# A change to a kernel

A Trainium2 kernel in Tile. Each change is traced through the code before it is run; then its result is given, and at the end why.

## The inputs

From the reference program:

~~~python
D_MODEL = 1024
BATCH = 1
SEQ = 256
DEPTH = 2
GRID_W = 64
CTX_LEN = 256
EPS = 1e-6
N_MOD = 6
S5_WIDTH = D_MODEL // 4
S5_GROUP = 16
S5_GROUPS = S5_WIDTH // S5_GROUP
S5_STATE = 64
S5_DT_MIN = 1e-3
S5_DT_MAX = 1e-1
RET_HEADS = 4
RET_WIDTH = 3 * D_MODEL // 8
RET_DV = RET_WIDTH // RET_HEADS
RET_DK = RET_DV // 2
RET_CHUNK = 128
ROPE_BASE = 10000.0
GLA_HEADS = 4
GLA_WIDTH = 3 * D_MODEL // 8
GLA_DV = GLA_WIDTH // GLA_HEADS
GLA_DK = GLA_DV // 2
GLA_RANK = 16
GLA_TAU = 16.0
GLA_CHUNK = 64
FFN_HIDDEN = -(-8 * D_MODEL // (3 * 256)) * 256
IN_SIZES = (S5_WIDTH,
            RET_HEADS * RET_DK, RET_HEADS * RET_DK, RET_WIDTH, RET_WIDTH,
            GLA_HEADS * GLA_DK, GLA_HEADS * GLA_DK, GLA_WIDTH, GLA_WIDTH, GLA_RANK, GLA_RANK,
            D_MODEL, D_MODEL, D_MODEL)
IN_DIM = sum(IN_SIZES)
kernel_name = 'hybrid_s5_retnet_gla_prefix_dit'
_first_inputs = setup_inputs
_narrow_inputs = setup_inputs
~~~

The reference program's inputs, by name, type and shape:

~~~text
x: float32 [1, 256, 1024]
c: float32 [1, 1024]
ctx: float32 [1, 256, 1024]
c_ctx: float32 [1024]
w_mod: float32 [2, 1024, 6144]
b_mod: float32 [2, 6144]
norm_mix: float32 [2, 1024]
norm_ffn: float32 [2, 1024]
w_in: float32 [2, 1024, 5664]
s5_lam_re: float32 [2, 2, 16, 64]
s5_lam_im: float32 [2, 2, 16, 64]
s5_log_dt: float32 [2, 2, 16]
s5_b_re: float32 [2, 16, 64, 16]
s5_b_im: float32 [2, 16, 64, 16]
s5_c_re: float32 [2, 16, 16, 64]
s5_c_im: float32 [2, 16, 16, 64]
s5_d: float32 [2, 256]
s5_glu_w: float32 [2, 256, 256]
s5_glu_b: float32 [2, 256]
ret_log_decay: float32 [2, 2, 4]
ret_gn: float32 [2, 384]
gla_gate_w: float32 [2, 2, 16, 192]
gla_gate_b: float32 [2, 2, 192]
gla_norm: float32 [2, 384]
w_br_s5: float32 [2, 256, 1024]
w_br_ret: float32 [2, 384, 1024]
w_br_gla: float32 [2, 384, 1024]
w_out: float32 [2, 1024, 1024]
w_ffn_in: float32 [2, 1024, 5632]
w_ffn_out: float32 [2, 2816, 1024]
norm_final: float32 [1024]
~~~

## The kernel

This version passes the check below. Parts that the changes do not touch are left out, as marked.

~~~python
import math
from contextlib import ExitStack, contextmanager
import numpy as np
import concourse.bass as bass
import concourse.tile as tile
from concourse import mybir
from concourse._compat import with_exitstack
F32 = mybir.dt.float32
F32R = mybir.dt.float32r
U8 = mybir.dt.uint8
AF = mybir.ActivationFunctionType
ALU = mybir.AluOpType
AX = mybir.AxisListType
PSUM = bass.MemoryType.PSUM
DRAM = bass.MemoryType.DRAM
D = 1024
KD = 8
CTX = 256
SEQ = 256
T = 512
DEPTH = 2
EPS = 1e-6
DK = 48
DV = 96
FH = 2816
KF = FH // 128
C_RQ, C_RK, C_RV, C_RG = 256, 448, 640, 1024
C_GQ, C_GK, C_GV, C_GG = 1408, 1600, 1792, 2176
C_Z, C_GATE = 2560, 2592
W_AHEAD = 20000
ON_VECTOR = ((0, 4), (0, 5), (1, 2), (1, 3), (1, 4), (1, 5))
N_ARENA = 20992
N_ZONE = 5632
PI_LO = 3.1415925
RND = 12582912.0
# ... lines 36 to 39 left out
GELU_A = 0.044715
GELU_S = math.sqrt(2.0 / math.pi)
QK_SCALE = DK ** -0.5
CI_ID, CI_E, CI_M, CI_P = 0, 128, 160, 224
CI_J, CI_COS, CI_SIN, CI_D, CI_SM = 224, 352, 608, 864, 1376
CI_W = 1888
# ... lines 46 to 55 left out
    nf = DK // 4
# ... lines 57 to 83 left out
    def __init__(self, arena, off, n, ap):
        self.arena, self.off, self.n, self.ap = arena, off, n, ap
class Arena:
    U = 64
    def __init__(self, ap, n):
        self.ap = ap
        self.clock = 0
        self.spare = None
        self.stamp = [0] * (n // self.U)
    def new(self, *shape, top=False):
        n = math.prod(shape)
        m = -(-n // self.U)
        best = None
        run = 0
        for e, s in enumerate(self.stamp):
            run = 0 if s is None else run + 1
            if run >= m:
                a = e - m + 1
                key = -a if top else max(self.stamp[a:e + 1])
                if best is None or key < best[0]:
                    best = (key, a)
        if not best:
            assert self.spare, (shape, self.map())
            return self.spare.new(*shape)
        a = best[1]
        self.stamp[a:a + m] = [None] * m
        off = a * self.U
        ap = self.ap[:, off:off + n]
        if len(shape) == 2:
            ap = ap.rearrange("p (a b) -> p a b", b=shape[1])
        elif len(shape) == 3:
            ap = ap.rearrange("p (a b c) -> p a b c", b=shape[1], c=shape[2])
        return Obj(self, a, m, ap)
    def map(self):
        return "".join("#" if s is None else "." for s in self.stamp)
    def drop(self, o):
        self.clock += 1
        assert all(s is None for s in self.stamp[o.off:o.off + o.n])
        self.stamp[o.off:o.off + o.n] = [self.clock] * o.n
class Hybrid:
    def __init__(self, ctx, tc, i, out):
        self.tc, self.nc = tc, tc.nc
        nc = self.nc
        self.V, self.S, self.P, self.G = nc.vector, nc.scalar, nc.tensor, nc.gpsimd
        self.i, self.out = i, out
        pool = lambda name, bufs, **k: ctx.enter_context(tc.tile_pool(name=name, bufs=bufs, **k))
# ... lines 130 to 137 left out
        self.sd = pool("sd", 1, space=PSUM)
        self.dram = pool("dram", 1, space=DRAM)
        self.cst = self.cpool.tile([128, CI_P], F32, name="cst")
        self.msk = self.cpool.tile([128, 256], U8, name="msk")
        self.par = self.cpool.tile([128, 128], F32, name="par")
        self.sil = self.cpool.tile([128, KD, 32], F32, name="sil")
        self.mod = self.cpool.tile([128, DEPTH, 4, KD, 2], F32, name="mod")
        self.mh = self.cpool.tile([128, 16], F32, name="mh")
        self.one = self.cpool.tile([128, 32], F32, name="one")
        self.hp = self.cpool.tile([128, 1], F32, name="hp")
        self.lgb = self.cpool.tile([128, DEPTH, 3, 8], F32, name="lgb")
        self.scl = self.cpool.tile([128, DEPTH, 8], F32, name="scl")
        self.unit = self.cpool.tile([128, 2, 32], F32, name="unit")
        self.rho8 = self.cpool.tile([128, 32], F32, name="rho8")
        self.arena = Arena(self.cpool.tile([128, N_ARENA], F32, name="arena"), N_ARENA)
        self.zone = Arena(self.cpool.tile([128, N_ZONE], F32, name="zone"), N_ZONE)
        self.where = self.arena
        self.rb = self.cpool.tile([128, 5, 2, KD, 128], F32R, name="rb")
# ... lines 156 to 158 left out
        self.xt = [None] * 4
# ... lines 160 to 169 left out
    def prio(self, delta):
        self.tc.cur_priority += delta
        self.delta += delta
        yield
        self.delta -= delta
        self.tc.cur_priority -= delta
    def nm(self, s):
        self.n += 1
        return f"{s}_{self.n}"
    def new(self, *shape, **k):
        return self.where.new(*shape, **k)
    @contextmanager
    def inside(self, arena):
        old, self.where = self.where, arena
        yield
        self.where = old
    def const(self, c0, n):
        o = self.new(n)
        self.q["misc"].dma_start(out=o.ap, in_=self.i["cst"][:, c0:c0 + n])
        return o
    def drop(self, *objs):
        for o in objs:
            o.arena.drop(o)
    def x_in(self, t):
        o = self.new(D, top=True)
        src = self.i["ctx" if t < 2 else "x"][0]
        self.q["x"].dma_start(out=o.ap, in_=src[128 * (t % 2):128 * (t % 2) + 128])
        return o
    def bank(self, pool=None):
        pool = pool or self.mx
        return pool.tile([128, 512], F32, tag="b", name=self.nm("b"))
    def act(self, out, in_, f, scale=1.0, bias=0.0):
        self.S.activation(out, in_, f, bias=bias, scale=scale)
    def tt(self, out, a, b, op):
        self.V.tensor_tensor(out=out, in0=a, in1=b, op=op)
    def stt(self, out, a, s, b, op0, op1):
        self.V.scalar_tensor_tensor(out=out, in0=a, scalar=s, in1=b, op0=op0, op1=op1)
    def ts(self, out, a, s1, s2, op0, op1=None):
        if op1 is None:
            self.V.tensor_scalar(out, a, s1, None, op0=op0)
        else:
            self.V.tensor_scalar(out, a, s1, s2, op0=op0, op1=op1)
    def mm_(self, out, l, r, start, stop, **k):
        self.P.matmul(out, l, r, start=start, stop=stop, **k)
    def mm3(self, out, w, h, start, stop):
        (wh, wl), (hh, hl) = w, h
        self.mm_(out, wh, hh, start, False)
        self.mm_(out, wh, hl, False, False)
        self.mm_(out, wl, hh, False, stop)
    def transpose(self, out, in_):
        k = in_.shape[0]
        self.P.transpose(out, in_, self.ident[:k, :k])
    def raw(self):
        return self.wraw.tile([128, 1024], F32, tag="raw", name=self.nm("raw"))
    def hilo(self):
        a = self.whl.tile([128, 1024], F32R, tag="hi", name=self.nm("hi"))
        b = self.whl.tile([128, 1024], F32R, tag="lo", name=self.nm("lo"))
        return a, b
    def split(self, hi, lo, src):
        self.act(hi, src, AF.Copy)
        self.tt(lo, src, hi.bitcast(F32), ALU.subtract)
    def wload(self, parts, shape):
        with self.prio(-W_AHEAD - self.delta):
            r = self.raw()
            n = math.prod(shape)
            v = r[:, :n].rearrange("p (a b) -> p a b", b=shape[1])
            for sl, src in parts(v):
                self.q["w"].dma_start(out=sl, in_=src)
            hi, lo = self.hilo()
            self.split(hi[:, :n], lo[:, :n], r[:, :n])
        return (hi[:, :n].rearrange("p (a b) -> p a b", b=shape[1]),
                lo[:, :n].rearrange("p (a b) -> p a b", b=shape[1]))
    def wcols(self, src, c0, n=128):
        return self.wload(lambda v: [(v, src[:, c0:c0 + n].rearrange("(k p) c -> p k c", p=128))],
                          (src.shape[0] // 128, n))
    def load_params(self):
        nc, i = self.nc, self.i
        va = self.new(128)
        nc.vector.memset(va.ap, 0.0)
        self.q["par0"].dma_start(out=va.ap[0:8], in_=i["c_ctx"].rearrange("(k p) -> k p", p=128))
        self.q["par0"].dma_start(out=va.ap[8:16], in_=i["c"][0].rearrange("(k p) -> k p", p=128))
        self.q["par0"].dma_start(out=va.ap[16:24], in_=i["norm_mix"][0].rearrange("(k p) -> k p", p=128))
        self.q["par0"].dma_start(out=self.cst, in_=i["cst"][:, 0:CI_P])
        nc.vector.memset(self.one, 1.0)
        nc.vector.memset(self.unit, 0.0)
        for x in range(2):
            nc.vector.memset(self.unit[:, x, x:x + 1], 1.0)
        nc.vector.memset(self.mh, -0.5)
        nc.vector.memset(self.hp, math.pi / 2)
        nc.vector.memset(self.sil, 0.0)
        b = self.bank()
        self.transpose(b[:, :128], va.ap)
        ct = self.new(16)
        th = self.new(16)
        nc.vector.tensor_copy(self.par[:, 0:8], b[:, 16:24])
        nc.vector.tensor_copy(ct.ap, b[:, 0:16])
        self.act(th.ap, ct.ap, AF.Tanh, scale=0.5)
        self.stt(ct.ap, th.ap, 1.0, ct.ap, ALU.add, ALU.mult)
        self.ts(self.sil[:, :, 0:2].rearrange("p k s -> p s k"),
                ct.ap.rearrange("p (s k) -> p s k", k=8), 0.5, None, ALU.mult)
        self.drop(va, ct, th)
# ... lines 271 to 278 left out
        rows = lambda ap: ap.rearrange("(k p) -> k p", p=128)
# ... lines 280 to 299 left out
    def mod_vec(self, l, m, gds):
        nc, i = self.nc, self.i
        b = self.bank(self.sd)[:, :256]
        ring = lambda: self.wmod.tile([128, D], F32, tag="wm", name=self.nm("wm"))
        c0 = D * m
# ... lines 305 to 334 left out
        rows = self.new(256)
# ... lines 336 to 357 left out
    def weave(order, **gens):
        while gens:
            for c in order:
                if c in gens:
                    try:
                        next(gens[c])
                    except StopIteration:
                        del gens[c]
    def aside(self, name, gen):
        self.side.append((name, gen))
    def asides(self, names):
        for c in names:
            if c == "p":
                self.aside("prep1", self.s5_prep(1, self.s5d[1]))
            else:
                l, m = (0, int(c)) if c.isdigit() else (1, "abcdef".index(c))
                self.aside(f"mod{l}{m}", self.mod_vec(l, m, self.gd[l]))
    def tick(self):
        if self.side:
            with self.inside(self.zone):
                try:
                    next(self.side[0][1])
                except StopIteration:
                    self.side.pop(0)
    def need(self, name):
        while any(n == name for n, _ in self.side):
            self.tick()
# ... lines 385 to 403 left out
        rows = self.new(128)
# ... lines 405 to 429 left out
    def gate_rows(self, gd):
        g = self.new(2, D, top=True)
        self.q["gd"].dma_start(out=g.ap, in_=gd.partition_broadcast(128))
        return g
    def rstd(self, x):
        junk = self.new(D)
        st = self.small.tile([128, 4], F32, tag="st", name=self.nm("st"))
        for nh in range(2):
            cs = slice(512 * nh, 512 * nh + 512)
            self.S.activation(junk.ap[:, cs], x[:, cs], AF.Square, scale=1.0 / 32, accum_out=st[:, nh:nh + 1])
        self.drop(junk)
        self.ts(st[:, 2:3], st[:, 0:1], st[:, 1:2], EPS, ALU.add, ALU.add)
        self.G.tensor_tensor(out=st[:, 3:4], in0=st[:, 2:3], in1=self.mh[:, 0:1], op=ALU.pow)
        return st[:, 3:4]
    def xscale(self, x, where=None):
        rs = self.rstd(x)
        xs = (where or self.arena).new(D)
        self.ts(xs.ap, x, rs, None, ALU.mult)
        return xs
# ... lines 449 to 469 left out
    def hmov(self, k, t0, t1):
        return tuple(self.rb[:, 1 + t0:1 + t1, x, k] for x in range(2))
    def proj(self, w, t0):
        b = self.bank(self.mm)[:, :128 * (4 - t0)]
        n = w[0].shape[1]
        for k in range(n):
            self.mm3(b, (w[0][:, k], w[1][:, k]), self.hmov(k, t0, 4), k == 0, k == n - 1)
        return b
# ... lines 478 to 480 left out
        rows = slice(256 * c, 256 * c + 256)
# ... lines 482 to 499 left out
    def pack_mms(self, banks, w, c, a=0, e=4, xs=range(4)):
        for x in xs:
            for k in range(2):
                kk = 2 * c + k
                self.mm3(banks[x][:, 128 * a:128 * e], (w[0][:, k, x], w[1][:, k, x]), self.hmov(kk, a, e),
                         kk == 0, kk == KD - 1)
    def pack_ctx_u(self, bank, w, c):
        for k in range(2):
            kk = 2 * c + k
            self.mm3(bank[0:64, 0:256], (w[0][:, k], w[1][:, k]), self.hmov(kk, 0, 2), kk == 0, kk == KD - 1)
    def pack_out(self, pk, banks, u_dr, res=None, lean=False):
        res = res or [self.new(T) for _ in range(4)]
        ups = [self.new(T) for _ in range(2)] if len(res) == 4 else res[4:]
# ... lines 513 to 535 left out
        banks = [self.bank(self.mm) for _ in range(4)]
# ... lines 537 to 543 left out
        return self.pack_out(0, banks, u_dr, lean=True)
    def pack(self, l, pk, u_dr, res=None):
        banks = [self.bank(self.mm) for _ in range(4)]
# ... lines 547 to 559 left out
        return self.pack_out(pk, banks, u_dr, res, lean=l > 0)
    def tokproj(self, l, cols, t0):
        ntot = sum(n for _, n in cols)
        w = self.i["w_in"][l]
        banks = [self.bank(self.mm) for _ in range(t0, 4)]
        for kk in range(4):
            def parts(v):
                o, res = 0, []
                for c, n in cols:
                    res.append((v[:, :, o:o + n], w[256 * kk:256 * kk + 256, c:c + n].rearrange("(k p) c -> p k c", p=128)))
                    o += n
                return res
            wt = self.wload(parts, (2, ntot))
            for t in range(t0, 4):
                for k in range(2):
                    kq = 2 * kk + k
                    hh, hl = self.rb[:, 1 + t, 0, kq], self.rb[:, 1 + t, 1, kq]
                    o = banks[t - t0][:, :ntot]
                    self.mm_(o, hh, wt[0][:, k], kq == 0, False)
                    self.mm_(o, hh, wt[1][:, k], False, False)
                    self.mm_(o, hl, wt[0][:, k], False, kq == KD - 1)
            self.tick()
        return banks
    def gla_v(self, l):
        banks = self.tokproj(l, [(C_GV, 384), (C_Z, 32)], 0)
        v, z = self.new(4, 384), self.new(4, 128)
        for t in range(4):
            self.act(v.ap[:, t], banks[t][:, :384], AF.Copy)
            self.nc.vector.tensor_copy(z.ap[:, t].rearrange("p (r c) -> p r c", c=32),
                                       banks[t][:, None, 384:416].to_broadcast([128, 4, 32]))
        b = self.bank()
        for t in range(4):
            self.transpose(b[:, 128 * t:128 * t + 128], z.ap[:, t])
        zt = self.new(T)
        self.act(zt.ap, b, AF.Copy)
        self.drop(z)
        return v, zt
    def gla_pair(self, l, p, q, k, v, zt, o, t0, gw, sm):
        nc = self.nc
        ql = 128 * t0
        qt, kt, st = [], [], []
        par = self.par[:, 32 * l:32 * l + 32]
        zb = [self.bank() for _ in range(2)]
        for d in range(2):
            rs = slice(32 * (2 * p + d), 32 * (2 * p + d) + 32)
            self.mm_(zb[d], gw.ap[rs], zt.ap[rs], True, True, tile_position=(rs.start, 0))
        for d in range(2):
            b = zb[d]
# ... lines 608 to 620 left out
            ebl = self.small.tile([128, 8], F32, tag="ebl", name=self.nm("ebl"))
# ... lines 622 to 650 left out
            S = self.new(8, 96)
# ... lines 652 to 662 left out
            st.append((S, order[0]))
            yield
        rows = [slice(64 * hq, 64 * hq + DK) for hq in range(2)]
        nt = 4 - t0
        for d in range(2):
            pb = [self.bank() for _ in range(2)]
            for t in range(nt):
                ts_ = slice(128 * t, 128 * t + 128)
                for hq in range(2):
                    self.mm_(pb[hq][:, ts_], kt[d].ap[rows[hq], ts_], qt[d].ap[rows[hq], ts_], True, True)
            for hq in range(2):
                nc.vector.copy_predicated(self.attb[2 * d + hq].ap[:, :nt],
                                          self.msk[:, None, 128 * d:128 * d + 128].to_broadcast([128, nt, 128]),
                                          pb[hq][:, :128 * nt].rearrange("p (t c) -> p t c", c=128))
        yield
        ob = [self.bank() for _ in range(2)]
        jobs = []
        for hq in range(2):
            hd = 2 * p + hq
            for t in range(nt):
                for d in range(2):
                    jobs.append((hq, ob[hq][:, 96 * t:96 * t + 96], self.attb[2 * d + hq].ap[:, t],
                                 v.ap[:, t0 + t, 96 * hd:96 * hd + 96]))
        for t in range(nt):
            for d in range(2):
                for hq in range(2):
                    for s in range(2):
                        n = 2 * (t0 + t) + s
                        if n != st[d][1]:
                            c0 = 64 * (n - 2 * t0)
                            jobs.append((hq, ob[hq][64 * s:64 * s + 64, 96 * t:96 * t + 96],
                                         qt[d].ap[rows[hq], c0:c0 + 64], st[d][0].ap[rows[hq], n]))
        ends = [[x for x, j in enumerate(jobs) if j[0] == hq] for hq in range(2)]
        for x, (hq, a, l_, r_) in enumerate(jobs):
            self.mm_(a, l_, r_, x == ends[hq][0], x == ends[hq][-1], skip_group_check=True)
        for hq in range(2):
            hd = 2 * p + hq
            self.act(o.ap[:, :, 96 * hd:96 * hd + 96], ob[hq][:, :96 * nt].rearrange("p (t c) -> p t c", c=96), AF.Copy)
        yield
        for x in qt + kt + [s[0] for s in st]:
            self.drop(x)
    def gla_setup(self, l):
        nc, i = self.nc, self.i
        self.attb = [self.new(2 if l else 4, 128) for _ in range(4)]
        for a in self.attb:
            nc.gpsimd.memset(a.ap, 0.0)
        gw = self.new(128)
        nc.gpsimd.memset(gw.ap, 0.0)
        for d in range(2):
            for q in range(2):
                r0 = 32 * (2 * q + d) + 16 * d
                self.q["misc"].dma_start(
                    out=gw.ap[r0:r0 + 16].rearrange("r (h c) -> r h c", c=64)[:, :, :DK],
                    in_=i["gla_gate_w"][l, d][:, 96 * q:96 * q + 96].rearrange("r (h c) -> r h c", c=DK))
        return gw, self.const(CI_SM, 512)
    def gla(self, l, qk, v, zt, o, t0, setup):
        gw, sm = setup
        for p in range(2):
            yield from self.gla_pair(l, p, qk[2 * p], qk[2 * p + 1], v, zt, o, t0, gw, sm)
            self.drop(qk[2 * p], qk[2 * p + 1])
        self.drop(v, zt, gw, sm, *self.attb)
    def ret_v(self, l, v):
        banks = self.tokproj(l, [(C_RV, 384)], 0)
        for t in range(4):
            self.act(v.ap[:, t], banks[t][:, :384], AF.Copy)
        return v
    def ret_masks(self, l, h, dm):
        f, b = h, 4 + h
        mm, mn, t = self.new(512), self.new(512), self.new(512)
        self.ts(mm.ap, dm, 0.0, self.lgb[:, l, 0, f:f + 1], ALU.max, ALU.mult)
        self.ts(t.ap, dm, 0.0, self.lgb[:, l, 1, b:b + 1], ALU.min, ALU.mult)
        self.tt(mm.ap, mm.ap, t.ap, ALU.add)
        self.act(mm.ap, mm.ap, AF.Exp)
        self.stt(mm.ap, dm, 0.0, mm.ap, ALU.is_equal, ALU.add)
        self.act(mn.ap, dm, AF.Exp, scale=self.lgb[:, l, 0, f:f + 1], bias=self.lgb[:, l, 2, f:f + 1])
        self.act(t.ap, dm, AF.Exp, scale=self.lgb[:, l, 1, b:b + 1], bias=self.lgb[:, l, 2, b:b + 1])
        self.tt(mn.ap, mn.ap, t.ap, ALU.add)
        self.drop(t)
        return mm, mn
    def ret(self, l, qk, v, o, t0):
        jcs = self.const(CI_J, 640)
        dmo = self.const(CI_D, 512)
# ... lines 745 to 754 left out
        self.drop(jcs)
        yield
        for pr in range(2):
            q, k = qk[2 * pr], qk[2 * pr + 1]
            hds = (2 * pr, 2 * pr + 1)
            masks = [self.ret_masks(l, hd, dmo.ap) for hd in hds]
            yield
            kinds = [] if t0 else [(0, 0, 0)]
            kinds += [(256, 0, 1), (256, 2, 0)]
            att = [{}, {}]
            for q0, s0, mi in kinds:
                bs = [self.bank() for _ in range(2)]
                for s in range(2):
                    for x in range(2):
                        rs = slice(64 * x, 64 * x + DK)
                        self.mm_(bs[x][:, 256 * s:256 * s + 256], k.ap[rs, 128 * (s0 + s):128 * (s0 + s) + 128],
                                 q.ap[rs, q0:q0 + 256], True, True)
                for x in range(2):
                    a = self.new(512) if q0 == 0 else masks[x][mi]
                    self.stt(a.ap, bs[x], QK_SCALE, masks[x][mi].ap, ALU.mult, ALU.mult)
                    att[x][q0, s0] = a
            yield
            for x, hd in enumerate(hds):
                ob = self.bank()
                for t in range(t0, 4):
                    q0 = 256 * (t // 2)
                    srcs = [(0, 0), (0, 1)] if t < 2 else [(0, 0), (0, 1), (2, 0), (2, 1)]
                    for n, (s0, s) in enumerate(srcs):
                        c0 = 256 * s + 128 * (t % 2)
                        self.mm_(ob[:, 96 * (t - t0):96 * (t - t0) + 96], att[x][q0, s0].ap[:, c0:c0 + 128],
                                 v.ap[:, s0 + s, 96 * hd:96 * hd + 96], n == 0, n == len(srcs) - 1)
                self.act(o.ap[:, :, 96 * hd:96 * hd + 96], ob[:, :96 * (4 - t0)].rearrange("p (t c) -> p t c", c=96),
                         AF.Copy)
                self.drop(*att[x].values())
            yield
        self.drop(v, dmo, *qk)
    def swish(self, l, col, t0):
        banks = self.tokproj(l, [(col, 384)], t0)
        dr = self.dram.tile([128, 4 - t0, 384], F32, name=self.nm("sw"))
        for t in range(4 - t0):
            g = self.gst.tile([128, 512], F32, tag="gs", name=self.nm("gs"))[:, :384]
            self.act(g, banks[t][:, :384], AF.Tanh, scale=0.5)
            self.stt(g, g, 1.0, banks[t][:, :384], ALU.add, ALU.mult)
            self.q["sst"].dma_start(out=dr[:, t], in_=g)
        return dr
    def head_norm(self, l, o, g_dr, center, gain, y, t0):
        nt = 4 - t0
        g = self.new(nt, 384)
        self.q["sld"].dma_start(out=g.ap, in_=g_dr)
        for h0 in range(0, nt, 2):
            ov = o.ap[:, h0:h0 + 2].rearrange("p t (h c) -> p (t h) c", c=96)
            gv = g.ap[:, h0:h0 + 2].rearrange("p t (h c) -> p (t h) c", c=96)
            st = self.small.tile([128, 2, 8], F32, tag="hn", name=self.nm("hn"))
# ... lines 808 to 827 left out
    def reduce_turn(self, x, n):
        k = self.new(*x.shape[1:])
        self.ts(k.ap, x, INV2PI, RND, ALU.mult, ALU.add)
        self.ts(k.ap, k.ap, RND, None, ALU.subtract)
        for c in (CW1, CW2, CW3):
            f = (lambda a: a) if len(x.shape) <= 3 else (lambda a: a.rearrange("p a b c -> p (a b) c"))
            self.stt(f(x), f(k.ap), -c, f(x), ALU.mult, ALU.add)
        self.ts(x, x, PI_LO, -PI_LO, ALU.min, ALU.max)
        self.drop(k)
    def cis(self, th, c, s):
        self.act(c, th, AF.Abs)
        self.act(s, th, AF.Sin)
        self.act(c, c, AF.Sin, scale=-1.0, bias=self.hp)
    def s5_tables(self):
        nc, i = self.nc, self.i
        rows = self.new(128)
# ... lines 844 to 864 left out
        th, mg, cs = self.new(ne, 32, top=True), self.new(ne, 32), self.new(ne, 32, top=True)
# ... lines 866 to 874 left out
        pr, pi = cs, th
# ... lines 876 to 896 left out
        self.s5t = (pr, pi, ph, f)
    def cmul(self, outr, outi, ar, ai, br, bi, neg_im=False):
        t = self.new(*outr.shape[1:])
        fl = lambda a: a.rearrange("p a b c -> p (a b c)") if len(a.shape) == 4 else a
        self.tt(outr, ar, br, ALU.mult)
        self.tt(t.ap, ai, bi, ALU.mult)
        self.tt(outr, outr, t.ap, ALU.subtract)
        self.tt(outi, ar, bi, ALU.mult)
        self.tt(t.ap, ai, br, ALU.mult)
        if neg_im:
            self.stt(fl(outi), fl(t.ap), -1.0, fl(outi), ALU.mult, ALU.subtract)
        else:
            self.tt(outi, outi, t.ap, ALU.add)
        self.drop(t)
    def s5_rot(self, l, d):
        pr, pi, ph, f = self.s5t
        rot = d["rot"] = self.dram.tile([128, 2, 16, 64], F32, name=self.nm("rot"))
# ... lines 914 to 924 left out
    def s5_prep(self, l, d):
        nc, i = self.nc, self.i
        pr, pi, ph, f = self.s5t
        ls = slice(16 * l, 16 * l + 16)
        for name, shape in (("wb", [128, 2, 16, 128]), ("wc", [128, 2, 16, 128]), ("k", [16, 32, 240])):
            d[name] = self.dram.tile(shape, F32, name=self.nm(name))
        braw, ct = self.new(2, 16, 16), self.new(2, 16, 16)
# ... lines 932 to 947 left out
        cneg = self.new(16, 16)
        self.act(cneg.ap, ct.ap[:, 1], AF.Copy, scale=-1.0)
        self.drop(*crs)
        bb = self.new(2, 17, 16)
# ... lines 952 to 956 left out
        for qd in range(4):
# ... lines 958 to 975 left out
            self.q["pwc"].dma_start(out=d["wc"][:, :, gs], in_=w.ap)
            kb = self.new(15, 16)
            parts = ((slice(0, 64), slice(8, 15), slice(0, 112), self.bank(self.sd)),
                     (slice(64, 128), slice(0, 7), slice(16, 128), self.bank()))
            for x in range(2):
                for q in range(4):
                    g = 4 * qd + q
                    for rows, lags, cols, b in parts:
                        self.mm_(b[32 * q:32 * q + 32, :112], bb.ap[rows, x, g:g + 2].rearrange("p g c -> p (g c)"),
                                 w.ap[rows, x, q, cols], x == 0, x == 1, tile_position=(rows.start, 32 * q))
            for rows, lags, cols, b in parts:
                self.act(kb.ap[:, lags], b[:, :112].rearrange("p (l c) -> p l c", c=16), AF.Copy)
            b = self.bank(self.sd)
            for x in range(2):
                for q in range(4):
                    g = 4 * qd + q
                    self.mm_(b[32 * q:32 * q + 32, :16], bb.ap[:, x, g:g + 2].rearrange("p g c -> p (g c)"),
                             (ct.ap[:, 0, g], cneg.ap[:, g])[x], x == 0, x == 1, tile_position=(0, 32 * q))
            self.act(kb.ap[:, 7:8], b[:, :16].rearrange("p (l c) -> p l c", c=16), AF.Copy)
            self.q["kb"].dma_start(out=d["k"][4 * qd:4 * qd + 4].rearrange("g c l -> (g c) l"),
                                   in_=kb.ap.rearrange("p l c -> p (l c)"))
            self.drop(w, kb)
            yield
        self.drop(ct, cneg, bb)
    def s5_core(self, l, d, u_dr, y_dr, t0):
# ... lines 1001 to 1004 left out
        for hf in range(2):
# ... lines 1006 to 1024 left out
            X = []
# ... lines 1026 to 1048 left out
            S = []
# ... lines 1050 to 1080 left out
        nt = 8 * nn
        p = self.par[:, 32 * l:32 * l + 32]
        gw = self.new(2, 256)
# ... lines 1084 to 1109 left out
    def gates(self, l, g_dr, js, t0):
        kept = {}
        for j in js:
            for b in range(3):
# ... lines 1114 to 1118 left out
                else:
                    s = self.gst.tile([128, 512], F32, tag="gs", name=self.nm("gs"))[:, :T - 128 * t0]
# ... lines 1121 to 1126 left out
        rf = self.rb.rearrange("p b x k c -> p (b x k c)")
# ... lines 1128 to 1162 left out
    def msplit(self, m, t, t0, js):
        src = m.ap[:, js, 128 * (t - t0):128 * (t - t0) + 128]
        hi, lo = self.rb[:, 1 + t, 0, js], self.rb[:, 1 + t, 1, js]
        self.act(hi, src, AF.Copy, scale=0.5)
        self.stt(lo, src, 0.5, hi.bitcast(F32), ALU.mult, ALU.subtract)
    def urgent(self):
        return self.prio(-2 * W_AHEAD)
    def residual(self, t, nh, ps, g):
        s = 0 if t < 2 else 1
        cs = slice(512 * nh, 512 * nh + 512)
        tmp = self.new(512)
        self.tt(tmp.ap, ps, g.ap[:, s, cs], ALU.mult)
        self.tt(self.xt[t].ap[:, cs], self.xt[t].ap[:, cs], tmp.ap, ALU.add)
        self.drop(tmp)
    def out_proj(self, l, g, t0):
        w_out = self.i["w_out"][l]
        for nh in range(2):
            ws = []
            for kk in range(4):
                ws.append(self.wload(lambda v: [(v, w_out[256 * kk:256 * kk + 256, 512 * nh:512 * nh + 512].rearrange(
                    "(k p) c -> p k c", p=128))], (2, 512)))
            for t in range(3, t0 - 1, -1):
                ps = self.bank(self.mm)
                for k in range(KD):
                    w = ws[k // 2]
                    self.mm3(ps, (self.rb[:, 1 + t, 0, k], self.rb[:, 1 + t, 1, k]), (w[0][:, k % 2], w[1][:, k % 2]),
                             k == 0, k == KD - 1)
                self.residual(t, nh, ps, g)
                self.tick()
    def ffn_in(self, l, t0):
        w = self.i["w_ffn_in"][l]
        n = T - 128 * t0
        G = [None] * KF
        for f in range(KF):
# ... lines 1197 to 1208 left out
            else:
                wa, wb = self.wcols(w, 128 * f), self.wcols(w, FH + 128 * f)
                pa = self.proj(wa, t0)
                self.tick()
                pb = self.proj(wb, t0)
# ... lines 1214 to 1221 left out
    def ffn_out(self, l, G, g, t0, t_base):
        w = self.i["w_ffn_out"][l]
        ts_ = slice(128 * (t0 - t_base), 128 * (t0 - t_base) + 256)
        banks = [[self.bank(self.mm) for _ in range(2)] for _ in range(2)]
        rg = self.rb[:, 0].rearrange("p x k c -> p (x k c)").rearrange("p (r x c) -> p r x c", x=2, c=256)
        tail = 3 if l else 2
        def mms(k, t, nh, wt, gh, gl):
            cs = slice(128 * t, 128 * t + 128)
            self.mm3(banks[t][nh], (gh[:, cs], gl[:, cs]), (wt[0][:, nh], wt[1][:, nh]), k == 0, k == KF - 1)
        late = []
# ... lines 1232 to 1245 left out
        for t in range(2):
            for nh in range(2):
                if t:
                    for k, wt, gh, gl in late:
                        mms(k, 1, nh, wt, gh, gl)
                self.residual(t0 + t, nh, banks[t][nh], g)
    def layer(self, l):
        nc = self.nc
        last = l == DEPTH - 1
        t0 = 2 if last else 0
        n = T - 128 * t0
        u_dr = self.dram.tile([256, 8, 64], F32, name=self.nm("udr"))
        if l == 0:
            with self.prio(-2 * W_AHEAD):
                self.load_params()
                brow = [self.wmod.tile([128, D], F32, tag="wm", name=self.nm("wm")) for _ in range(2)]
# ... lines 1262 to 1275 left out
        else:
# ... lines 1277 to 1279 left out
            x_dr = self.dram.tile([2, 128, D], F32, name=self.nm("xdr"))
# ... lines 1281 to 1283 left out
        if l == 0:
            self.s5d = [{}, {}]
            self.gd = [{m: self.dram.tile([2, D], F32, name=self.nm("gd")) for m in (2, 5)} for _ in range(2)]
# ... lines 1287 to 1293 left out
        g_dr = self.dram.tile([24, 128, n], F32, name=self.nm("gdr"))
        gv, zt = self.gla_v(l)
# ... lines 1296 to 1300 left out
        for _ in range((99, 2)[l]):
# ... lines 1302 to 1308 left out
        y_dr = self.dram.tile([256, 8, n // 8], F32, name=self.nm("ydr"))
# ... lines 1310 to 1335 left out
        G = self.ffn_in(l, t0)
        self.need(f"mod{l}5")
        g5 = self.gate_rows(self.gd[l][5])
        for tt in range(t0, 4, 2):
            self.ffn_out(l, G, g5, tt, t0)
        self.drop(g5, G[-1])
    def final_gain(self):
        self.nf = self.new(D)
        self.q["fin"].dma_start(out=self.nf.ap, in_=self.i["norm_final"].partition_broadcast(128))
    def final(self):
        nf = self.nf
        for t in range(2):
            x = self.xt[2 + t].ap
            rs = self.rstd(x)
            y = self.new(D)
            for nh in range(2):
                cs = slice(512 * nh, 512 * nh + 512)
                self.stt(y.ap[:, cs], x[:, cs], rs, nf.ap[:, cs], ALU.mult, ALU.mult)
                self.q["out"].dma_start(out=self.out[0, 128 * t:128 * t + 128, cs], in_=y.ap[:, cs])
@with_exitstack
def hybrid_kernel(ctx: ExitStack, tc: tile.TileContext, ins: dict, out: bass.AP):
    k = Hybrid(ctx, tc, ins, out)
    for l in range(DEPTH):
        k.layer(l)
    k.final()
_INS = ['x', 'c', 'ctx', 'c_ctx', 'w_mod', 'b_mod', 'norm_mix', 'norm_ffn', 'w_in',
# ... lines 1362 to 1364 left out
_OUTS = [((1, SEQ, D), 'float32')]
def kernel(**inputs):
# ... lines 1367 to 1372 left out
    for name, a in given.items():
        arrays[f"in_{name}_dram"] = a
        args[name] = nc.dram_tensor(f"in_{name}_dram", a.shape, mybir.dt.from_np(a.dtype), kind="ExternalInput").ap()
    shape, dtype = _OUTS[0]
    out = nc.dram_tensor("out_0_dram", shape, mybir.dt.from_np(np.dtype(dtype)), kind="ExternalOutput").ap()
# ... lines 1378 to 1382 left out
~~~

## The check

Each version is built for the chip and then run in the instruction-level simulator with its race detector on. The run must end, and the outputs must be finite and agree with the reference within bounds. A version can fail by a data race, a semaphore race, a deadlock, NaN or inf, wrong values, a read of memory that it has not written, or a refusal by the build. The simulator fills memory that was never written with NaN and refuses most reads of bytes that still belong to an earlier tile. Tile gives a tile its slot at its first write; tiles of one tag take their slots in the order in which the code first writes them, while other ready work may be reordered; a deadlock over slots is found when the kernel is built.

## Change 1, to the kernel above

~~~diff
--- before.py
+++ after.py
@@ -228,20 +228,24 @@
     def split(self, hi, lo, src):
         self.act(hi, src, AF.Copy)
         self.tt(lo, src, hi.bitcast(F32), ALU.subtract)
-    def wload(self, parts, shape):
+    def wload(self, parts, shape, block=None):
         with self.prio(-W_AHEAD - self.delta):
             r = self.raw()
             n = math.prod(shape)
             v = r[:, :n].rearrange("p (a b) -> p a b", b=shape[1])
             for sl, src in parts(v):
                 self.q["w"].dma_start(out=sl, in_=src)
-            hi, lo = self.hilo()
+            if block is None:
+                hi, lo = self.hilo()
+            else:
+                rf = self.rb[:, block].rearrange("p x k c -> p x (k c)")
+                hi, lo = rf[:, 0], rf[:, 1]
             self.split(hi[:, :n], lo[:, :n], r[:, :n])
         return (hi[:, :n].rearrange("p (a b) -> p a b", b=shape[1]),
                 lo[:, :n].rearrange("p (a b) -> p a b", b=shape[1]))
-    def wcols(self, src, c0, n=128):
+    def wcols(self, src, c0, n=128, block=None):
         return self.wload(lambda v: [(v, src[:, c0:c0 + n].rearrange("(k p) c -> p k c", p=128))],
-                          (src.shape[0] // 128, n))
+                          (src.shape[0] // 128, n), block)
     def load_params(self):
         nc, i = self.nc, self.i
         va = self.new(128)
@@ -437,9 +441,10 @@
         for nh in range(2):
             cs = slice(512 * nh, 512 * nh + 512)
             self.S.activation(junk.ap[:, cs], x[:, cs], AF.Square, scale=1.0 / 32, accum_out=st[:, nh:nh + 1])
+            if nh == 0:
+                self.ts(st[:, 2:3], st[:, 0:1], EPS, None, ALU.add)
         self.drop(junk)
-        self.ts(st[:, 2:3], st[:, 0:1], st[:, 1:2], EPS, ALU.add, ALU.add)
-        self.G.tensor_tensor(out=st[:, 3:4], in0=st[:, 2:3], in1=self.mh[:, 0:1], op=ALU.pow)
+        self.G.tensor_scalar(st[:, 3:4], st[:, 1:2], st[:, 2:3], -0.5, op0=ALU.add, op1=ALU.pow)
         return st[:, 3:4]
     def xscale(self, x, where=None):
         rs = self.rstd(x)
@@ -582,16 +587,15 @@
         return banks
     def gla_v(self, l):
         banks = self.tokproj(l, [(C_GV, 384), (C_Z, 32)], 0)
-        v, z = self.new(4, 384), self.new(4, 128)
+        v, z = self.new(4, 384), self.new(4, 32)
         for t in range(4):
             self.act(v.ap[:, t], banks[t][:, :384], AF.Copy)
-            self.nc.vector.tensor_copy(z.ap[:, t].rearrange("p (r c) -> p r c", c=32),
-                                       banks[t][:, None, 384:416].to_broadcast([128, 4, 32]))
+            self.nc.vector.tensor_copy(z.ap[:, t], banks[t][:, 384:416])
         b = self.bank()
         for t in range(4):
-            self.transpose(b[:, 128 * t:128 * t + 128], z.ap[:, t])
+            self.transpose(b[0:32, 128 * t:128 * t + 128], z.ap[:, t])
         zt = self.new(T)
-        self.act(zt.ap, b, AF.Copy)
+        self.act(zt.ap[0:32], b[0:32], AF.Copy)
         self.drop(z)
         return v, zt
     def gla_pair(self, l, p, q, k, v, zt, o, t0, gw, sm):
@@ -599,12 +603,9 @@
         ql = 128 * t0
         qt, kt, st = [], [], []
         par = self.par[:, 32 * l:32 * l + 32]
-        zb = [self.bank() for _ in range(2)]
         for d in range(2):
-            rs = slice(32 * (2 * p + d), 32 * (2 * p + d) + 32)
-            self.mm_(zb[d], gw.ap[rs], zt.ap[rs], True, True, tile_position=(rs.start, 0))
-        for d in range(2):
-            b = zb[d]
+            b = self.bank()
+            self.mm_(b, gw.ap[0:32, 2 * d + p], zt.ap[0:32], True, True)
             gb = par[:, 26 + 2 * d + p:27 + 2 * d + p]
             e, la = self.new(T), self.new(T)
             self.act(e.ap, b, AF.Abs, bias=gb)
@@ -662,57 +663,49 @@
             kt.append(kk)
             st.append((S, order[0]))
             yield
-        rows = [slice(64 * hq, 64 * hq + DK) for hq in range(2)]
-        nt = 4 - t0
-        for d in range(2):
-            pb = [self.bank() for _ in range(2)]
-            for t in range(nt):
-                ts_ = slice(128 * t, 128 * t + 128)
-                for hq in range(2):
-                    self.mm_(pb[hq][:, ts_], kt[d].ap[rows[hq], ts_], qt[d].ap[rows[hq], ts_], True, True)
-            for hq in range(2):
-                nc.vector.copy_predicated(self.attb[2 * d + hq].ap[:, :nt],
-                                          self.msk[:, None, 128 * d:128 * d + 128].to_broadcast([128, nt, 128]),
-                                          pb[hq][:, :128 * nt].rearrange("p (t c) -> p t c", c=128))
-        yield
-        ob = [self.bank() for _ in range(2)]
-        jobs = []
         for hq in range(2):
             hd = 2 * p + hq
-            for t in range(nt):
+            rs = slice(64 * hq, 64 * hq + DK)
+            ab = []
+            for d in range(2):
+                pb = self.bank()
+                for t in range(t0, 4):
+                    ts_ = slice(128 * (t - t0), 128 * (t - t0) + 128)
+                    self.mm_(pb[:, ts_], kt[d].ap[rs, ts_], qt[d].ap[rs, ts_], True, True)
+                buf = self.attb[d]
+                nt = 4 - t0
+                nc.vector.copy_predicated(buf.ap[:, :nt],
+                                          self.msk[:, None, 128 * d:128 * d + 128].to_broadcast([128, nt, 128]),
+                                          pb[:, :128 * nt].rearrange("p (t c) -> p t c", c=128))
+                ab.append(buf)
+            ob = self.bank()
+            for t in range(t0, 4):
+                reg = slice(96 * (t - t0), 96 * (t - t0) + 96)
+                jobs = [(ob[:, reg], ab[d].ap[:, t - t0], v.ap[:, t, 96 * hd:96 * hd + 96]) for d in range(2)]
                 for d in range(2):
-                    jobs.append((hq, ob[hq][:, 96 * t:96 * t + 96], self.attb[2 * d + hq].ap[:, t],
-                                 v.ap[:, t0 + t, 96 * hd:96 * hd + 96]))
-        for t in range(nt):
-            for d in range(2):
-                for hq in range(2):
                     for s in range(2):
-                        n = 2 * (t0 + t) + s
+                        n = 2 * t + s
                         if n != st[d][1]:
                             c0 = 64 * (n - 2 * t0)
-                            jobs.append((hq, ob[hq][64 * s:64 * s + 64, 96 * t:96 * t + 96],
-                                         qt[d].ap[rows[hq], c0:c0 + 64], st[d][0].ap[rows[hq], n]))
-        ends = [[x for x, j in enumerate(jobs) if j[0] == hq] for hq in range(2)]
-        for x, (hq, a, l_, r_) in enumerate(jobs):
-            self.mm_(a, l_, r_, x == ends[hq][0], x == ends[hq][-1], skip_group_check=True)
-        for hq in range(2):
-            hd = 2 * p + hq
-            self.act(o.ap[:, :, 96 * hd:96 * hd + 96], ob[hq][:, :96 * nt].rearrange("p (t c) -> p t c", c=96), AF.Copy)
-        yield
+                            jobs.append((ob[64 * s:64 * s + 64, reg], qt[d].ap[rs, c0:c0 + 64], st[d][0].ap[rs, n]))
+                jobs.append(jobs.pop(1))
+                for x, (a, l_, r_) in enumerate(jobs):
+                    self.mm_(a, l_, r_, x == 0, x == len(jobs) - 1)
+            self.act(o.ap[:, :, 96 * hd:96 * hd + 96], ob[:, :96 * (4 - t0)].rearrange("p (t c) -> p t c", c=96), AF.Copy)
+            yield
         for x in qt + kt + [s[0] for s in st]:
             self.drop(x)
     def gla_setup(self, l):
         nc, i = self.nc, self.i
-        self.attb = [self.new(2 if l else 4, 128) for _ in range(4)]
+        self.attb = [self.new(4, 128) for _ in range(2)]
         for a in self.attb:
             nc.gpsimd.memset(a.ap, 0.0)
-        gw = self.new(128)
-        nc.gpsimd.memset(gw.ap, 0.0)
+        gw = self.new(4, 128)
+        nc.gpsimd.memset(gw.ap[0:32], 0.0)
         for d in range(2):
             for q in range(2):
-                r0 = 32 * (2 * q + d) + 16 * d
                 self.q["misc"].dma_start(
-                    out=gw.ap[r0:r0 + 16].rearrange("r (h c) -> r h c", c=64)[:, :, :DK],
+                    out=gw.ap[16 * d:16 * d + 16, 2 * d + q].rearrange("r (h c) -> r h c", c=64)[:, :, :DK],
                     in_=i["gla_gate_w"][l, d][:, 96 * q:96 * q + 96].rearrange("r (h c) -> r h c", c=DK))
         return gw, self.const(CI_SM, 512)
     def gla(self, l, qk, v, zt, o, t0, setup):
@@ -754,38 +747,31 @@
             self.drop(t)
         self.drop(jcs)
         yield
-        for pr in range(2):
-            q, k = qk[2 * pr], qk[2 * pr + 1]
-            hds = (2 * pr, 2 * pr + 1)
-            masks = [self.ret_masks(l, hd, dmo.ap) for hd in hds]
-            yield
+        for hd in range(4):
+            masks = self.ret_masks(l, hd, dmo.ap)
+            q, k = qk[2 * (hd // 2)], qk[2 * (hd // 2) + 1]
+            rs = slice(64 * (hd % 2), 64 * (hd % 2) + DK)
             kinds = [] if t0 else [(0, 0, 0)]
             kinds += [(256, 0, 1), (256, 2, 0)]
-            att = [{}, {}]
+            att = {}
             for q0, s0, mi in kinds:
-                bs = [self.bank() for _ in range(2)]
+                b = self.bank()
                 for s in range(2):
-                    for x in range(2):
-                        rs = slice(64 * x, 64 * x + DK)
-                        self.mm_(bs[x][:, 256 * s:256 * s + 256], k.ap[rs, 128 * (s0 + s):128 * (s0 + s) + 128],
-                                 q.ap[rs, q0:q0 + 256], True, True)
-                for x in range(2):
-                    a = self.new(512) if q0 == 0 else masks[x][mi]
-                    self.stt(a.ap, bs[x], QK_SCALE, masks[x][mi].ap, ALU.mult, ALU.mult)
-                    att[x][q0, s0] = a
-            yield
-            for x, hd in enumerate(hds):
-                ob = self.bank()
-                for t in range(t0, 4):
-                    q0 = 256 * (t // 2)
-                    srcs = [(0, 0), (0, 1)] if t < 2 else [(0, 0), (0, 1), (2, 0), (2, 1)]
-                    for n, (s0, s) in enumerate(srcs):
-                        c0 = 256 * s + 128 * (t % 2)
-                        self.mm_(ob[:, 96 * (t - t0):96 * (t - t0) + 96], att[x][q0, s0].ap[:, c0:c0 + 128],
-                                 v.ap[:, s0 + s, 96 * hd:96 * hd + 96], n == 0, n == len(srcs) - 1)
-                self.act(o.ap[:, :, 96 * hd:96 * hd + 96], ob[:, :96 * (4 - t0)].rearrange("p (t c) -> p t c", c=96),
-                         AF.Copy)
-                self.drop(*att[x].values())
+                    self.mm_(b[:, 256 * s:256 * s + 256], k.ap[rs, 128 * (s0 + s):128 * (s0 + s) + 128],
+                             q.ap[rs, q0:q0 + 256], True, True)
+                a = self.new(512)
+                self.stt(a.ap, b, QK_SCALE, masks[mi].ap, ALU.mult, ALU.mult)
+                att[q0, s0] = a
+            ob = self.bank()
+            for t in range(t0, 4):
+                q0 = 256 * (t // 2)
+                srcs = [(0, 0), (0, 1)] if t < 2 else [(0, 0), (0, 1), (2, 0), (2, 1)]
+                for x, (s0, s) in enumerate(srcs):
+                    c0 = 256 * s + 128 * (t % 2)
+                    self.mm_(ob[:, 96 * (t - t0):96 * (t - t0) + 96], att[q0, s0].ap[:, c0:c0 + 128],
+                             v.ap[:, s0 + s, 96 * hd:96 * hd + 96], x == 0, x == len(srcs) - 1)
+            self.act(o.ap[:, :, 96 * hd:96 * hd + 96], ob[:, :96 * (4 - t0)].rearrange("p (t c) -> p t c", c=96), AF.Copy)
+            self.drop(*att.values(), *masks)
             yield
         self.drop(v, dmo, *qk)
     def swish(self, l, col, t0):
@@ -975,23 +961,17 @@
             self.cmul(wv[:, 0], wv[:, 1], pw(pr, 8), pw(pi, 8), bx(ct.ap[:, 0]), bx(ct.ap[:, 1]), neg_im=True)
             self.q["pwc"].dma_start(out=d["wc"][:, :, gs], in_=w.ap)
             kb = self.new(15, 16)
-            parts = ((slice(0, 64), slice(8, 15), slice(0, 112), self.bank(self.sd)),
-                     (slice(64, 128), slice(0, 7), slice(16, 128), self.bank()))
-            for x in range(2):
+            for rows, lags, cols in ((slice(0, 64), slice(8, 15), slice(0, 112)),
+                                     (slice(64, 128), slice(0, 7), slice(16, 128)), (slice(0, 128), slice(7, 8), None)):
+                b = self.bank(self.sd)
+                nl = 16 * (lags.stop - lags.start)
                 for q in range(4):
                     g = 4 * qd + q
-                    for rows, lags, cols, b in parts:
-                        self.mm_(b[32 * q:32 * q + 32, :112], bb.ap[rows, x, g:g + 2].rearrange("p g c -> p (g c)"),
-                                 w.ap[rows, x, q, cols], x == 0, x == 1, tile_position=(rows.start, 32 * q))
-            for rows, lags, cols, b in parts:
-                self.act(kb.ap[:, lags], b[:, :112].rearrange("p (l c) -> p l c", c=16), AF.Copy)
-            b = self.bank(self.sd)
-            for x in range(2):
-                for q in range(4):
-                    g = 4 * qd + q
-                    self.mm_(b[32 * q:32 * q + 32, :16], bb.ap[:, x, g:g + 2].rearrange("p g c -> p (g c)"),
-                             (ct.ap[:, 0, g], cneg.ap[:, g])[x], x == 0, x == 1, tile_position=(0, 32 * q))
-            self.act(kb.ap[:, 7:8], b[:, :16].rearrange("p (l c) -> p l c", c=16), AF.Copy)
+                    for x in range(2):
+                        lt = bb.ap[rows, x, g:g + 2].rearrange("p g c -> p (g c)")
+                        rt = w.ap[rows, x, q, cols] if cols else (ct.ap[:, 0, g], cneg.ap[:, g])[x]
+                        self.mm_(b[32 * q:32 * q + 32, :nl], lt, rt, x == 0, x == 1, tile_position=(rows.start, 32 * q))
+                self.act(kb.ap[:, lags], b[:, :nl].rearrange("p (l c) -> p l c", c=16), AF.Copy)
             self.q["kb"].dma_start(out=d["k"][4 * qd:4 * qd + 4].rearrange("g c l -> (g c) l"),
                                    in_=kb.ap.rearrange("p l c -> p (l c)"))
             self.drop(w, kb)
@@ -1167,17 +1147,21 @@
         self.stt(lo, src, 0.5, hi.bitcast(F32), ALU.mult, ALU.subtract)
     def urgent(self):
         return self.prio(-2 * W_AHEAD)
-    def residual(self, t, nh, ps, g):
+    def residual(self, t, nh, ps, g, a=0, e=512):
         s = 0 if t < 2 else 1
-        cs = slice(512 * nh, 512 * nh + 512)
-        tmp = self.new(512)
-        self.tt(tmp.ap, ps, g.ap[:, s, cs], ALU.mult)
-        self.tt(self.xt[t].ap[:, cs], self.xt[t].ap[:, cs], tmp.ap, ALU.add)
-        self.drop(tmp)
+        cs = slice(512 * nh + a, 512 * nh + e)
+        with self.urgent():
+            tmp = self.new(e - a)
+            self.tt(tmp.ap, ps[:, a:e], g.ap[:, s, cs], ALU.mult)
+            self.tt(self.xt[t].ap[:, cs], self.xt[t].ap[:, cs], tmp.ap, ALU.add)
+            self.drop(tmp)
     def out_proj(self, l, g, t0):
         w_out = self.i["w_out"][l]
         for nh in range(2):
             ws = []
+            if nh and l:
+                wf = self.i["w_ffn_in"][l]
+                self.first = [self.wcols(wf, c0, block=b) for b, c0 in enumerate((0, FH, 128))]
             for kk in range(4):
                 ws.append(self.wload(lambda v: [(v, w_out[256 * kk:256 * kk + 256, 512 * nh:512 * nh + 512].rearrange(
                     "(k p) c -> p k c", p=128))], (2, 512)))
@@ -1207,7 +1191,9 @@
                                          k == 0, k == KD - 1)
                 pa, pb = four[2 * f:2 * f + 2]
             else:
-                wa, wb = self.wcols(w, 128 * f), self.wcols(w, FH + 128 * f)
+                own = self.first if l else []
+                wa = own[2 * f] if 2 * f < len(own) else self.wcols(w, 128 * f)
+                wb = own[2 * f + 1] if 2 * f + 1 < len(own) else self.wcols(w, FH + 128 * f)
                 pa = self.proj(wa, t0)
                 self.tick()
                 pb = self.proj(wb, t0)
@@ -1245,10 +1231,16 @@
             self.tick()
         for t in range(2):
             for nh in range(2):
-                if t:
-                    for k, wt, gh, gl in late:
-                        mms(k, 1, nh, wt, gh, gl)
-                self.residual(t0 + t, nh, banks[t][nh], g)
+                halves = ((0, 256), (256, 512)) if l and t and nh else ((0, 512),)
+                for a, e in halves:
+                    if t:
+                        for x, (k, wt, gh, gl) in enumerate(late):
+                            cs = slice(128, 256)
+                            self.mm3(banks[1][nh][:, a:e], (gh[:, cs], gl[:, cs]),
+                                     (wt[0][:, nh, a:e], wt[1][:, nh, a:e]), False, x == len(late) - 1)
+                    self.residual(t0 + t, nh, banks[t][nh], g, a, e)
+            if l:
+                self.final(t)
     def layer(self, l):
         nc = self.nc
         last = l == DEPTH - 1
@@ -1342,22 +1334,27 @@
     def final_gain(self):
         self.nf = self.new(D)
         self.q["fin"].dma_start(out=self.nf.ap, in_=self.i["norm_final"].partition_broadcast(128))
-    def final(self):
+    def final(self, t):
         nf = self.nf
-        for t in range(2):
+        with self.urgent():
             x = self.xt[2 + t].ap
-            rs = self.rstd(x)
             y = self.new(D)
             for nh in range(2):
                 cs = slice(512 * nh, 512 * nh + 512)
-                self.stt(y.ap[:, cs], x[:, cs], rs, nf.ap[:, cs], ALU.mult, ALU.mult)
+                self.tt(y.ap[:, cs], x[:, cs], nf.ap[:, cs], ALU.mult)
+            rs = self.rstd(x)
+            for nh in range(2):
+                cs = slice(512 * nh, 512 * nh + 512)
+                if nh:
+                    self.act(y.ap[:, cs], y.ap[:, cs], AF.Copy, scale=rs)
+                else:
+                    self.ts(y.ap[:, cs], y.ap[:, cs], rs, None, ALU.mult)
                 self.q["out"].dma_start(out=self.out[0, 128 * t:128 * t + 128, cs], in_=y.ap[:, cs])
 @with_exitstack
 def hybrid_kernel(ctx: ExitStack, tc: tile.TileContext, ins: dict, out: bass.AP):
     k = Hybrid(ctx, tc, ins, out)
     for l in range(DEPTH):
         k.layer(l)
-    k.final()
 _INS = ['x', 'c', 'ctx', 'c_ctx', 'w_mod', 'b_mod', 'norm_mix', 'norm_ffn', 'w_in',
         's5_lam_re', 's5_lam_im', 's5_log_dt', 's5_b_re', 's5_b_im', 's5_c_re', 's5_c_im', 's5_d', 's5_glu_w', 's5_glu_b',
         'ret_log_decay', 'ret_gn', 'gla_gate_w', 'gla_gate_b', 'gla_norm',
~~~

### Trace

1. The hunks.
- `wload`/`wcols`: with `block`, hi/lo are views of `rb[:, block]`.
- `rstd`: the EPS add moves into the loop; the pow becomes a GpSimd `tensor_scalar` with pointer `st[:, 2:3]`.
- `gla_v`: `z` is (4, 32); only partitions 0:32 of `b` and `zt` are written.
- `gla_pair`, gate: one bank per `d`, operands `gw.ap[0:32, 2*d+p]`, `zt.ap[0:32]`.
- `gla_pair`, attention: loop per `hq`, `attb[d]` shared, one group per `t` in `ob`, `skip_group_check` gone.
- `gla_setup`: two `attb`, `gw` (4, 128), new layout.
- `ret`: loop per head, fresh `a`.
- `s5_prep`: three groups in turn, all in pool `sd`.
- `residual`: column range, `urgent`.
- `out_proj`: layer 1 preloads three weights into `rb` blocks 0, 1, 2.
- `ffn_in`: reads `self.first`.
- `ffn_out`: late matmuls in halves; calls `final(t)`.
- `final`: per tile; the old call is removed.

2. The deciding lines for `rb` block 0 in `merge` and `ffn_out`, the norm that refills `rb`, and the `late` loop are left out.

3. `rstd`. It computes `(st1 + (st0 + EPS)) ** -0.5`, equal to the old value with `mh = -0.5`. `st[:, 2]` is written at nh=0, and `st[:, 1]` at nh=1, both before the GpSimd read. All operands are fp32 in SBUF, so GpSimd reaches them. Does GpSimd take `pow` as op1 with a pointer scalar? The Trainium skill does not say. This stays open as a build risk.

4. Gate matmul. The transpose of `z.ap[:, t]`, [128, 32], gives [32, 128] in `b[0:32, 128t:128t+128]`; t=0..3 covers 512 columns. `zt.ap[0:32]` is copied, and the printed reader takes `[0:32]` only. The DMA for (d, q) writes rows `16d:16d+16` of plane `2d+q`; the reader takes plane `2d+p`. For d=1, p=0, plane 2 holds weights in rows 16:32, and rows 0:16 are zero from `memset(gw.ap[0:32], 0.0)`. The old layout had the same `16 * d` offset inside its 32 rows. K=32, M=128, N=512 fits one bank.

5. `attb` reuse. hq=0 writes `attb[0]` and `attb[1]` under masks `128*d`, and the `ob` matmuls read them; hq=1 overwrites them with the same masks. Masked-off elements keep the memset zero. The buffers are slices of the `arena` tile, so Tile orders the write after the read. Size 4 covers nt=4 and nt=2.

6. `ob` groups. Can a `start` clear an open group's bits? The Trainium skill, "PSUM — Partial Sum Buffer", states that a first matmul clears bits, not data, over the bank on the quadrants it writes. At t=t0, job 0 writes `ob[:, 0:96]` on 128 partitions with start. The 64-partition jobs then add. `jobs.append(jobs.pop(1))` puts the full-height d=1 job last, with stop. The next `t` starts after that, so the finished columns keep their data. The last is `ob[:, 288:384]` in layer 0. Each group opens and closes on one full region, which suits the restored group check. Row tiles: for hq=1, `qt[d].ap[64:112]` runs as a row tile at 64 between full-height matmuls in the same bank. That page warns about different row tiles of one tiling mode; here all partial jobs of a bank share `rs`, one row tile.

7. `ret`. Per head, masks (2×512) and up to three `a` (3×512) are live; the old code held six such objects, so the peak falls. The keys of `att` give distinct objects, and masks are dropped once. Indices `hd//2` and `hd%2` match the old pairs.

8. `s5_prep`. For each part, q=0..3 opens and closes its group (x=0, 1) on quadrant `32q`, with nl = 112, 112, 16. `cols` is `None` only for the third part; a slice is truthy. With `sd` at one buffer, each tile is written, read by `act`, then released before the next. No two are needed together, so no slot cycle arises.

9. Preload into `rb`. In layer 1, t0=2. `out_proj` reads `rb[:, 1+t]` for t=3, 2, that is blocks 4 and 3; `proj` reads `hmov(k, 2, 4)`, blocks 3:5. Blocks 0, 1, 2 are disjoint from these. Each half is 8×128 = 1024 = n. Earlier readers of blocks 1 and 2 (`tokproj(..., 0)`) precede in program order, so Tile orders the split behind them. In `ffn_in`, f=0 takes `own[0]` (column 0) and `own[1]` (FH); f=1 takes `own[2]` (128), and `wb` loads FH+128 since 3 < 3 is false. `ffn_out` views block 0 as `rg` only after `ffn_in`. Whether anything in between rewrites these blocks falls under step 2. The preload takes no `hi` or `lo` slot, only holding one `raw` slot until its split, which depends on earlier program-order work.

10. Late halves, layer 1, t=1, nh=1. The group on `banks[1][1]` was opened over 512 columns by `mms` at k=0, with no stop yet. The sequence is now:
- half (0, 256): late matmuls into `[:, 0:256]`, start False, stop on the last;
- `residual` reads `ps[:, 0:256]` on VectorE;
- half (256, 512): matmuls into `[:, 256:512]`, start False, stop on the last;
- `residual` reads `ps[:, 256:512]`.

Values: no start intervenes, the bits stay set, and stop has no effect on the chip, so the second half accumulates correctly. Bank conflict? The VectorE read of 0:256 and the TensorE writes to 256:512 share bank and quadrants. Tile serialises same-bank pairs of two engines within one tile, so the writes wait for the read. Group check? After the stop on the first half, the second half accumulates without start and without `skip_group_check`. The old `gla_pair` needed that flag where groups shared a bank irregularly. How the check treats a partial-column stop is not printed, and the Trainium skill does not say. If it tracks per bank region, it refuses here; if per column, it accepts. Layer 0 and nh=0 use (0, 512), with stop on the last late entry as before.

11. `final(t)`. In layer 1 `ffn_out` runs once with t0=2, and `final(t)` follows all the `residual` calls on `xt[2+t]`. `y = x*nf`, then `* rs`, equals the old product. `rs` is a [128, 1] fp32 pointer, legal as ScalarE scale. Is `self.nf` set by then? The call to `final_gain` is unchanged and left out; `layer` ends at `self.drop(g5, G[-1])`, and `hybrid_kernel` makes no such call, so it precedes `ffn_out`. Space grows by `y` (twice 1024) and `junk` while `G[-1]` is live; the total cannot be formed.

12. Weighing. No printed line gives a certain fault. Open risks, in order met: a build refusal of GpSimd `pow` in `tensor_scalar`, arena space in `final`, and the group check at step 10. The riskiest new access is the write to `banks[1][1][:, 256:512]` after the read of 0:256; it is closed by both being slices of one `self.bank(self.mm)` tile. The forecast is a pass, with refusal the main alternative.

Verdict before the run: it passes the check (chance of passing: 57 in 100).

### Result

The version was refused by the build.

~~~text
AssertionError: tensor_scalar on nc.gpsimd: op0=add and op1=pow must each be one of bypass, add, subtract, mult, max, min, is_equal, is_gt, is_ge, is_le, is_lt, the Pool engine's TENSOR_SCALAR op set (neuron-cc: NCC_IXCG966 "Instruction engine check failed (Pool)"; a bit-vector op pair is a Vector-engine-only form there, NCC_IBIR766). not_equal and the bit-vector ops run on nc.vector.tensor_scalar; divide, pow, mod and abs_max on neither engine's tensor_scalar
  line 1357, in hybrid_kernel: k.layer(l)
  line 1257, in layer: xs = [self.xscale(x.ap, self.arena if t > 1 else self.zone) for t, x in enumerate(xin)]
  line 450, in xscale: rs = self.rstd(x)
  line 447, in rstd: self.G.tensor_scalar(st[:, 3:4], st[:, 1:2], st[:, 2:3], -0.5, op0=ALU.add, op1=ALU.pow)
~~~

## Why change 1 failed

Another version passed the same check. Against the failing version:

~~~diff
--- before.py
+++ after.py
@@ -211,11 +211,11 @@
             self.V.tensor_scalar(out, a, s1, s2, op0=op0, op1=op1)
     def mm_(self, out, l, r, start, stop, **k):
         self.P.matmul(out, l, r, start=start, stop=stop, **k)
-    def mm3(self, out, w, h, start, stop):
+    def mm3(self, out, w, h, start, stop, **k):
         (wh, wl), (hh, hl) = w, h
-        self.mm_(out, wh, hh, start, False)
-        self.mm_(out, wh, hl, False, False)
-        self.mm_(out, wl, hh, False, stop)
+        self.mm_(out, wh, hh, start, False, **k)
+        self.mm_(out, wh, hl, False, False, **k)
+        self.mm_(out, wl, hh, False, stop, **k)
     def transpose(self, out, in_):
         k = in_.shape[0]
         self.P.transpose(out, in_, self.ident[:k, :k])
@@ -441,10 +441,9 @@
         for nh in range(2):
             cs = slice(512 * nh, 512 * nh + 512)
             self.S.activation(junk.ap[:, cs], x[:, cs], AF.Square, scale=1.0 / 32, accum_out=st[:, nh:nh + 1])
-            if nh == 0:
-                self.ts(st[:, 2:3], st[:, 0:1], EPS, None, ALU.add)
         self.drop(junk)
-        self.G.tensor_scalar(st[:, 3:4], st[:, 1:2], st[:, 2:3], -0.5, op0=ALU.add, op1=ALU.pow)
+        self.ts(st[:, 2:3], st[:, 0:1], st[:, 1:2], EPS, ALU.add, ALU.add)
+        self.G.tensor_tensor(out=st[:, 3:4], in0=st[:, 2:3], in1=self.mh[:, 0:1], op=ALU.pow)
         return st[:, 3:4]
     def xscale(self, x, where=None):
         rs = self.rstd(x)
@@ -1237,7 +1236,7 @@
                         for x, (k, wt, gh, gl) in enumerate(late):
                             cs = slice(128, 256)
                             self.mm3(banks[1][nh][:, a:e], (gh[:, cs], gl[:, cs]),
-                                     (wt[0][:, nh, a:e], wt[1][:, nh, a:e]), False, x == len(late) - 1)
+                                     (wt[0][:, nh, a:e], wt[1][:, nh, a:e]), False, x == len(late) - 1, skip_group_check=a > 0)
                     self.residual(t0 + t, nh, banks[t][nh], g, a, e)
             if l:
                 self.final(t)
~~~

The change rewrote the end of `rstd` as `self.G.tensor_scalar(st[:, 3:4], st[:, 1:2], st[:, 2:3], -0.5, op0=ALU.add, op1=ALU.pow)`. `self.G` is `nc.gpsimd`.

The deciding rule comes from the message. On the Pool engine, both ops of `tensor_scalar` must be among bypass, add, subtract, mult, max, min, is_equal, is_gt, is_ge, is_le and is_lt. `add` is in that set and `pow` is not. The message adds that `pow` is on neither engine's `tensor_scalar`, so moving the line to `nc.vector` would be refused too (not run).

The assertion fires while the instruction is being traced, on the path `k.layer(l)`, `xscale`, `rstd`, likely the first call of `rstd`, in layer 0. The build stops there, so this run tests nothing traced later.

The repair restores the two lines of the passing kernel. `self.ts(st[:, 2:3], st[:, 0:1], st[:, 1:2], EPS, ALU.add, ALU.add)` forms the sum on VectorE. `self.G.tensor_tensor(out=st[:, 3:4], in0=st[:, 2:3], in1=self.mh[:, 0:1], op=ALU.pow)` takes the power, with the exponent read from `mh`, which is set to -0.5. `pow` on GpSimd stood in the passing kernel as well, but in `tensor_tensor`, which the build accepts. This is a cure: the same value, through an accepted instruction.

On a chip. The build refuses this version, so no program exists and nothing reaches a chip.

The trace in hindsight. Step 3 asked the right question, "Does GpSimd take `pow` as op1 with a pointer scalar?", and left it "open as a build risk". The pointer scalar was beside the point; the op itself is refused.

Step 12 went wrong. It wrote "No printed line gives a certain fault", then listed this risk first in order met and forecast a pass. It left open whether an op accepted in `tensor_tensor` carries over to `tensor_scalar` and gave that risk too little weight; the quoted sentence is false, since the printed `tensor_scalar` line in `rstd` is refused outright.

The printed code gave a hint but no proof. The passing kernel runs `nc.vector.memset(self.mh, -0.5)` and feeds that constant to `tensor_tensor`, where an immediate would have been simpler, and no printed `tensor_scalar` of it uses `pow`.

Of the other risks in step 12, arena space in `final` closes, since the passing version keeps that code. The failing build stopped before the group check of step 10. The passing version also lets `mm3` pass on `**k` and sets `skip_group_check=a > 0` on the late matmuls. These lines have no part in the reported refusal, and neither run shows whether the check accepts the second half without the flag (not run).

To carry over. When a change moves an ALU op from one instruction form to another, as `pow` from `tensor_tensor` to `tensor_scalar` on GpSimd here, check the op against the new form's op set. By the build's message, divide, pow, mod and abs_max are accepted in `tensor_scalar` on neither GpSimd nor VectorE.
